# A change to a kernel

A Trainium2 kernel in Tile. Each change is traced through the code before it is run; then its result is given, and at the end why.

## The inputs

From the reference program:

~~~python
D_MODEL = 1024
BATCH = 1
SEQ = 512
DEPTH = 1
GRID_W = 64
CTX_LEN = 256
N_MIX_GROUPS = 4
D_GROUP = D_MODEL // N_MIX_GROUPS
D_MIX = N_MIX_GROUPS * D_GROUP
A_HEADS = 4
A_QK = 32
A_V = D_GROUP // A_HEADS
Q_BLOCK = 128
ROPE_BASE = 10000.0
B_HEADS = 4
B_DIM = D_GROUP // B_HEADS
WIN_R = 8
WIN_C = 16
POOL_SIZES = (2, 4, 8, 16)
POOL_CH = D_GROUP // len(POOL_SIZES)
HY_CH = D_GROUP
HY_ORDER = 2
HY_SHORT = 3
HY_BANDS = 16
HY_EMB = 1 + 2 * HY_BANDS
HY_HIDDEN = 64
HY_SIN_FREQ = 1.0
HY_MIN_DECAY = math.log(1e-2) / 1.5
HY_MAX_DECAY = math.log(1e-2) / 0.3
D_IN = 2 * A_HEADS * 2 * A_QK + A_HEADS * A_V + 3 * B_HEADS * B_DIM + D_GROUP + (HY_ORDER + 1) * HY_CH
N_EXPERTS = 16
N_EXPERT_GROUPS = 4
TOPK_GROUPS = 1
TOP_K = 2
D_EXPERT = 512
EPS = 1e-6
kernel_name = 'hybrid_diffusion_parallel_heads_moe'
F32 = jnp.float32
_drawn_inputs = setup_inputs
def setup_inputs(seed: int = 0) -> dict:
    key = jax.random.key(seed)
    ks = iter(jax.random.split(key, 40))
    def nrm(shape, s):
        return s * jax.random.normal(next(ks), shape, F32)
    return {
        'x': nrm((BATCH, SEQ, D_MODEL), 1.0),
        'c': nrm((BATCH, D_MODEL), 1.0),
        'ctx': nrm((BATCH, CTX_LEN, D_MODEL), 1.0),
        'c_ctx': nrm((D_MODEL,), 1.0),
        'norm1_g': 1.0 + nrm((DEPTH, D_MODEL), 0.1),
        'norm2_g': 1.0 + nrm((DEPTH, D_MODEL), 0.1),
        'ada_w': nrm((DEPTH, D_MODEL, 6 * D_MODEL), 0.5 * D_MODEL ** -0.5),
        'ada_b': nrm((DEPTH, 6 * D_MODEL), 0.02),
        'w_in': nrm((DEPTH, D_MODEL, D_IN), D_MODEL ** -0.5),
        'w_out': nrm((DEPTH, D_MIX, D_MODEL), D_MIX ** -0.5),
        'a_lambda': nrm((DEPTH, 4, A_QK), 0.1),
        'a_subln_g': 1.0 + nrm((DEPTH, A_V), 0.1),
        'b_rpb': nrm((DEPTH, B_HEADS, 2 * WIN_R - 1, 2 * WIN_C - 1), 0.1),
        'pool_w': nrm((DEPTH, len(POOL_SIZES), POOL_CH, POOL_CH), POOL_CH ** -0.5),
        'pool_scale': 1.0 + nrm((DEPTH, D_GROUP), 0.1),
        'hy_short_w': nrm((DEPTH, HY_SHORT, (HY_ORDER + 1) * HY_CH), 0.5),
        'hy_short_b': nrm((DEPTH, (HY_ORDER + 1) * HY_CH), 0.02),
        'hy_f_w1': nrm((DEPTH, HY_EMB, HY_HIDDEN), HY_EMB ** -0.5),
        'hy_f_b1': nrm((DEPTH, HY_HIDDEN), 0.1),
        'hy_f_w2': nrm((DEPTH, HY_HIDDEN, HY_HIDDEN), HY_HIDDEN ** -0.5),
        'hy_f_b2': nrm((DEPTH, HY_HIDDEN), 0.1),
        'hy_f_w3': nrm((DEPTH, HY_HIDDEN, HY_ORDER * 2 * HY_CH), HY_HIDDEN ** -0.5),
        'hy_f_b3': nrm((DEPTH, HY_ORDER * 2 * HY_CH), 0.1),
        'hy_skip': nrm((DEPTH, HY_ORDER, HY_CH), 0.5),
        'router_w': nrm((D_MODEL, N_EXPERTS), D_MODEL ** -0.5),
        'router_b': nrm((N_EXPERTS,), 0.01),
        'moe_w1': nrm((DEPTH, N_EXPERTS, D_MODEL, D_EXPERT), D_MODEL ** -0.5),
        'moe_w3': nrm((DEPTH, N_EXPERTS, D_MODEL, D_EXPERT), D_MODEL ** -0.5),
        'moe_w2': nrm((DEPTH, N_EXPERTS, D_EXPERT, D_MODEL), D_EXPERT ** -0.5),
        'final_g': 1.0 + nrm((D_MODEL,), 0.1),
    }
def setup_inputs(seed=0):
    import zlib
    import numpy as np
    out = dict(_drawn_inputs(seed))
    spreads = {}
    factors = {'a_lambda': 8.0, 'b_rpb': 32.416, 'a_subln_g': 3.203, 'pool_scale': 3.227}
    for name, (base, spread) in spreads.items():
        noise = np.random.default_rng([zlib.crc32(name.encode()), seed]).standard_normal(out[name].shape)
        drawn = base * np.exp(spread * noise) if base else spread * noise
        out[name] = jnp.asarray(drawn.astype(out[name].dtype))
    for name, factor in factors.items():
        out[name] = (out[name] * factor).astype(out[name].dtype)
    return out
~~~

## The kernel

This version passes the check below. Parts that the changes do not touch are left out, as marked.

~~~python
import math
from contextlib import ExitStack
import concourse.bass as bass
import concourse.tile as tile
from concourse import mybir
from concourse._compat import with_exitstack
F32 = mybir.dt.float32
F32R = mybir.dt.float32r
I32 = mybir.dt.int32
AF = mybir.ActivationFunctionType
ALU = mybir.AluOpType
AX = mybir.AxisListType
PSUM = bass.MemoryType.PSUM
DRAM = bass.MemoryType.DRAM
S = 512
# ... lines 16 to 30 left out
C_ID, C_ROT, C_BONE, C_ONES, C_LT = 0, 128, 256, 384, 512
# ... lines 32 to 41 left out
def tile_hybrid_block(ctx, tc, ins, out):
    nc = tc.nc
    V, A, G, T, SY = nc.vector, nc.scalar, nc.gpsimd, nc.tensor, nc.sync
# ... lines 45 to 50 left out
    def classes(pool, *sizes):
        def get(shape, dt, name, bufs=None):
            n = 4 * math.prod(shape[1:])
            for size, cnt in sizes:
                if n <= size:
                    return pool.tile(shape, dt, tag=f"c{size}", name=name, bufs=cnt)
            raise ValueError(name)
        return get
# ... lines 59 to 64 left out
        T.matmul(ps, a[0], b[0], start=start, stop=False)
        T.matmul(ps, a[0], b[1], start=False, stop=False)
        T.matmul(ps, a[1], b[0], start=False, stop=stop)
# ... lines 68 to 73 left out
    dr = ctx.enter_context(tc.tile_pool(name="dr", bufs=1, space=DRAM))
    NRAW, NWH = 2, 2
    class Weights:
        def __init__(self, srcs, ahead=2, tags=("raw",)):
            self.srcs, self.ahead, self.tags = srcs, ahead, tags
            self.raw, self.hi, self.ld, self.n = {}, {}, {}, 0
        def load(self, upto):
            for i in range(len(self.raw), min(upto, len(self.srcs))):
# ... lines 82 to 84 left out
                self.ld[i] = SY.dma_start(t, self.srcs[i][0])
                self.raw[i] = t
        def split(self, upto):
            for i in range(len(self.hi), min(upto, len(self.srcs))):
                self.load(i + 1)
                if not self.srcs[i][1]:
# ... lines 91 to 94 left out
                if len(self.srcs[i]) > 2:
                    self.srcs[i][2](self.raw[i])
                split(hi, lo, self.raw[i], self.srcs[i][1])
                self.hi[i] = [hi, lo]
        def next(self):
            self.n += 1
            return self.get(self.n - 1)
        def get(self, i):
            self.load(i + 1 + self.ahead)
            self.split(i + 1)
            if self.hi[i] is None:
                return self.raw[i]
            return self.hi[i]
    def behind(ins, first, sync=True):
        kind = mybir.DependencyClass.Sync if sync else mybir.DependencyClass.NoSync
        tc.add_manual_dep(ins.ins, first.ins.name, mybir.DependencyInfo(kind, mybir.DependencyReason.DATA),
# ... lines 111 to 127 left out
    SY.dma_start(cvec, ins["cc"])
    ca = cst.tile([128, NC_A], F32, name="ca")
    SY.dma_start(ca, ins["ca"])
    ident = ca[:, C_ID:C_ID + 128]
    rotp = ca[:, C_ROT:C_ROT + 128]
    bone = ca[:, C_BONE:C_BONE + 128]
    ones = ca[:, C_ONES:C_ONES + 128]
# ... lines 135 to 139 left out
    vec = cst.tile([128, ins["vec"].shape[1]], F32, name="vec")
    SY.dma_start(vec, ins["vec"])
# ... lines 142 to 147 left out
    G.dma_start(w1s, ins["hw1"])
    w2s = cst.tile([64, 66], F32, name="w2s")
    G.dma_start(w2s, ins["hw2"])
    epsb = cst.tile([128, 1], F32, name="epsb")
    V.memset(epsb, EPS)
    xd, cd = ins["x"], ins["ctx"]
# ... lines 154 to 161 left out
    rowd = dr.tile([4, 1024], F32, name="rowd")
# ... lines 163 to 166 left out
    def xbank(name, shape=(128, 512)):
        return psx.tile(list(shape), F32, tag="x", name=name, bufs=2)
    def jbank(name, shape=(128, 512)):
        return psx.tile(list(shape), F32, tag="j", name=name, bufs=2)
    def tbank(name, shape=(128, 512)):
        return pst.tile(list(shape), F32, tag="t", name=name, bufs=4)
    W1 = Weights([(ins["ada1"][c], None) for c in range(8)], ahead=5, tags=("raw", "wh", "wl"))
    htp, htp_s = open_pool("htp", "right")
    def hslot(i, shape, name):
        return htp.tile(shape, F32R, tag=f"h{i}", name=name, bufs=1)
# ... lines 177 to 179 left out
        A.activation(dst, ssq, AF.Sqrt, scale=1.0 / n, bias=epsb)
        V.reciprocal(dst, dst)
    def load_x(src, nt, first=None):
        xs = []
        for j in range(nt):
            t = t1.tile([128, 1024], F32, tag="xin", name="xin", bufs=6)
            d = SY.dma_start(t, src[j * 128:(j + 1) * 128, :])
            if first is not None:
                behind(d, first, False)
            xs.append(t)
# ... lines 190 to 203 left out
    SY.dma_start(zt, ins["zt"])
    w3s = fw([65, 1024], F32, "w3s")
    SY.dma_start(w3s, ins["hw3"])
    dec = fw([128, 4, 256], F32, "dec")
    SY.dma_start(dec, ins["dec"])
# ... lines 209 to 212 left out
    SY.dma_start(skp, ins["skip"].partition_broadcast(128))
    dftf = [[dftp.tile([128, 2, 4, 128], F32R, name=f"fwd{ft}{q}") for q in range(2)] for ft in range(2)]
    def sine(dst, p, bias):
        u = fw([64, 512], F32, "su")
        k = fw([64, 512], F32, "sk")
        V.tensor_scalar(u, p, bias, None, op0=ALU.add)
        V.tensor_scalar(k, u, TWO_PI_INV, MAGIC, op0=ALU.mult, op1=ALU.add)
        V.tensor_scalar(k, k, MAGIC, None, op0=ALU.subtract)
        V.scalar_tensor_tensor(u, k, -PI_A, u, op0=ALU.mult, op1=ALU.add)
        V.scalar_tensor_tensor(u, k, -PI_B, u, op0=ALU.mult, op1=ALU.add)
        V.scalar_tensor_tensor(u, k, -PI_C, u, op0=ALU.mult, op1=ALU.add)
        V.tensor_scalar(u, u, PI_MAX, -PI_MAX, op0=ALU.min, op1=ALU.max)
        A.activation(dst, u, AF.Sin)
    def filters():
        p = xbank("f1", (64, 512))
        T.matmul(p, w1s, zt, start=True, stop=True)
# ... lines 229 to 232 left out
        p = xbank("f2", (64, 512))
# ... lines 234 to 238 left out
        for n in range(2):
            hh = fw([128, 4, 2, 256], F32, "hh")
            sqs = fw([128, 2, 256], F32, "sqs")
            for j in range(4):
                p = xbank("f3")
                T.matmul(p, h2[:, j * 128:(j + 1) * 128], w3s[:, n * 512:(n + 1) * 512], start=True, stop=True)
                V.tensor_tensor(hh[:, j], p.rearrange("p (a c) -> p a c", a=2),
                                dec[:, j, None, :].to_broadcast([128, 2, 256]), op=ALU.mult)
# ... lines 247 to 250 left out
                if n == 0 and j in (1, 2):
                    for q in range(2):
                        behind(G.dma_start(dftf[j - 1][q], ins["dftf"][:, j - 1, q]), W1.ld[LD_D])
# ... lines 254 to 261 left out
            ss = xbank("ss", (128, 256))
            for dd in range(2):
                T.matmul(ss, ones, sqs[:, dd, :], start=(dd == 0), stop=(dd == 1))
# ... lines 265 to 268 left out
            for ft in range(2):
                fwd = dftf[ft]
                pk = []
                for m in range(4):
                    p = xbank("fk", (128, 256))
                    for st in range(2):
                        j = (m % 2) * 2 + st
                        mm3(p, [w[:, st, m, :] for w in fwd], [w[:, j] for w in hsp["s" if m < 2 else "d"]],
                            st == 0, st == 1)
                    if m % 2 == 0:
                        t2 = fw([128, 2, 256], F32, "fk")
                        pk.append(t2)
                    V.tensor_tensor(t2[:, m % 2], p, rn, op=ALU.mult)
                    if m == 0:
                        V.scalar_tensor_tensor(t2[:, 0], skp[:, n], 1.0 / 512.0, t2[:, 0], op0=ALU.mult, op1=ALU.add)
                    yield m % 2
                k = fw([128, 4, 256], F32, "kt")
                G.tensor_add(k[:, 0, :], pk[0][:, 0], pk[0][:, 1])
                G.tensor_add(k[:, 1, :], pk[1][:, 0], pk[1][:, 1])
                G.tensor_sub(k[:, 2, :], pk[0][:, 0], pk[0][:, 1])
                G.tensor_sub(k[:, 3, :], pk[1][:, 1], pk[1][:, 0])
# ... lines 290 to 295 stand in the diff
    sel = cst.tile([34, 2], F32, name="sel")
    V.memset(sel, 0.0)
    for q in (0, 32):
        V.tensor_copy(sel[q:q + 2], ident[q:q + 2, q:q + 2])
    adr = [t1.tile([34, 256], F32, name=f"adr{i}") for i in range(2)]
    for t in adr:
        V.memset(t, 0.0)
    def ada1():
        for c in range(8):
            wv = W1.next().rearrange("p (k n) -> p k n", k=8)
            p = jbank("ad", (34, 256))
            for k in range(8):
                q = k % 2 * 32
                T.matmul(p[q:q + 2], sl[:, k, :], wv[:, k, :], start=(k < 2), stop=(k >= 6))
            r = adr[c % 2]
# ... lines 311 to 315 left out
        V.tensor_tensor(md, pm, adab[:, :, None].to_broadcast([128, 16, 2]), op=ALU.add)
        V.tensor_scalar_add(m1, md[:, 8:16, :], 1.0)
        V.tensor_tensor(m1, m1, n1g[:, :, None].to_broadcast([128, 8, 2]), op=ALU.mult)
    def modulate(xs, vi):
        nt = len(xs)
        n = nt * 128
        for k in range(8):
            p = tbank("xt")
            for j in range(nt):
                T.transpose(p[:, j * 128:(j + 1) * 128], xs[j][:, k * 128:(k + 1) * 128], ident)
# ... lines 326 to 331 left out
            V.tensor_scalar(hf[:, :n], p[:, :n], m1[:, k, vi:vi + 1], md[:, k, vi:vi + 1], op0=ALU.mult, op1=ALU.add)
            (G if k % 2 else V).tensor_sub(lo, hf[:, :n], f(hi))
            yield
    flt = filters()
    def some(g, n):
        for _ in range(n):
            next(g, None)
    some(flt, 3)
    norm_x(xs_l)
    ad1 = ada1()
    some(ad1, 4)
    some(flt, 5)
    run(ad1)
    hT = [[hslot(q * 2 + i, [128, 4, 512], f"ht{q}{i}") for i in range(2)] for q in range(2)]
    hC = [hslot(4 + q, [128, 8, 256], f"hc{q}") for q in range(2)]
    xs_c = load_x(cd, 2, W1.ld[7])
    run(modulate(xs_l, 0))
    norm_x(xs_c)
# ... lines 350 to 378 stand in the diff
    for g, nx in zip(GS, GS[1:] + (None,)):
        if nx is not None:
            at[nx] = len(srcs)
            srcs.append((ins["w_in"][nx], G))
        ada_at[g] = [ada_seq.pop(0) for _ in range(ADA_N.get(g, 0))]
# ... lines 384 to 393 stand in the diff
            t = t.rearrange("p (k n) -> p k n", k=4)
            g = gb["g1"][:, None, half * 512:(half + 1) * 512].to_broadcast([128, 4, 512])
            V.tensor_tensor(t, t, g, op=ALU.mult)
        return go
    gb = {}
    srcs += [(ins["w_out"][half * 2 + kh], G, gate_w(half)) for kh in (1, 0) for half in range(2)]
    W2 = Weights(srcs)
    acc_of = {}
    fins = []
    def flush():
        while fins:
            ada_fin(*fins.pop())
    def mid(g, get):
        k = GS.index(g) + 1
# ... lines 408 to 419 stand in the diff
        return [t.rearrange("p (k n) -> p k n", k=8) for t in w]
    def proj_T(g, with_ctx, use, get=None):
        w = proj_w(g)
        for m in range(2):
            pl = jbank("pl")
            for k in range(8):
                mm3(pl, [t[:, k, m * 128:(m + 1) * 128] for t in w], [hT[q][k // 4][:, k % 4, :] for q in range(2)],
                    k == 0, k == 7)
                if k % 2 == 1:
                    yield
            pc = None
            if with_ctx:
                pc = jbank("pc", (128, 256))
                for k in range(8):
# ... lines 434 to 437 left out
            if m == 0:
                mid(g, get)
            use(m, pl, pc)
    def proj_N(g, use, get):
        w = proj_w(g)
        for j in range(6):
            p = jbank("pn", (128, 256))
# ... lines 445 to 450 left out
            if j == 2:
                mid(g, get)
            use(j, p)
    mixt, put = {}, []
    def put_mix(get, kt_, src):
# ... lines 456 to 459 left out
        put.append(kt_)
        t = get([128, 2, 512], F32R, "mx")
        split(t[:, 0], t[:, 1], src)
        SY.dma_start(mixd[kt_ // 2, :, :, kt_ % 2, :], f(t[:]))
# ... lines 464 to 474 left out
    def use_aqk(dst, rope, scale=1.0):
        def use(m, pl, pc):
# ... lines 477 to 480 left out
            t = pw([128, 512], F32, "at")
# ... lines 482 to 490 left out
            for i in range(2):
                SY.dma_start(dst[i, m * 128:(m + 1) * 128, :], f(qs[:, i, :n]))
        return use
    def put_v(dst, get):
        def use(j, p):
            t = get([128, 256], F32, "bvs")
            (A.copy if j % 2 else V.tensor_copy)(t, p)
            SY.dma_start(dst[j * 128:(j + 1) * 128, :], t)
        return use
    def projA():
        rope = pw([128, 2, 512], F32, "rope")
        G.dma_start(rope, ins["rope"])
# ... lines 503 to 515 left out
    def short_conv(u, g, m, pl):
# ... lines 517 to 519 left out
        A.activation(u, hb, AF.Identity, scale=shw[:, 6 + ct:7 + ct], bias=shb[:, ct:ct + 1])
        V.scalar_tensor_tensor(u[:, 1:512], hb[:, 0:511], shw[:, ct:ct + 1], u[:, 1:512], op0=ALU.mult, op1=ALU.add)
        V.scalar_tensor_tensor(u[:, 0:511], hb[:, 1:512], shw[:, 12 + ct:13 + ct], u[:, 0:511], op0=ALU.mult,
                               op1=ALU.add)
    def tr_time(u):
        p = sbank("ut")
        uu = u.rearrange("p (s q) -> p s q", q=2)
        for j in range(4):
            T.transpose(p[:, j * 128:(j + 1) * 128], uu[:, (j % 2) * 128:(j % 2) * 128 + 128, j // 2], ident)
# ... lines 529 to 542 left out
    for par in range(2):
        for q in range(2):
            G.dma_start(dfti[par][q], ins["dfti"][:, par, q])
    def spectra(n, src, ys, n0, n1):
        for ft in range(2):
            fwd = dftf[ft]
            K = hw([128, 4, 256], F32, "kt")
            SY.dma_start(K, kspec[n, ft])
            bank = xbank if ft == 0 else sbank
            pe, po = bank("pe"), bank("po")
            for par, pp in ((0, pe), (1, po)):
                for cs in range(2):
                    for st in range(2):
                        mm3(pp[:, cs * 256:(cs + 1) * 256],
                            [w[:, st, cs * 2 + par, :] for w in fwd],
# ... lines 558 to 585 left out
            ys.append(y)
            if ft == 1:
                yield n1 - n1 // 2
    def hyconv():
# ... lines 590 to 592 left out
        for par in range(2):
            p = xbank("pz")
            gi = dfti[par]
            for st in range(2):
                for ft in range(2):
                    for cs in range(2):
                        mm3(p[:, st * 256:(st + 1) * 256],
                            [gi[q][:, ft, cs, st * 128:(st + 1) * 128] for q in range(2)],
                            [ys[ft][:, q, par * 2 + cs, :] for q in range(2)],
                            ft == 0 and cs == 0, ft == 1 and cs == 1)
# ... lines 603 to 608 left out
        for m in range(2):
            p = xbank("py")
            for par in range(2):
                for ft in range(2):
                    for cs in range(2):
                        mm3(p[:, par * 256:(par + 1) * 256],
                            [ys[ft][:, q, par * 2 + cs, m * 128:(m + 1) * 128] for q in range(2)],
                            [dfti[par][q][:, ft, cs, :] for q in range(2)],
                            ft == 0 and cs == 0, ft == 1 and cs == 1)
            o = hw([128, 512], F32, "mo")
            for par in range(2):
                V.tensor_tensor(o.rearrange("p (c q r) -> p q r c", q=2, r=8)[:, par],
                                p[:, par * 256:(par + 1) * 256].rearrange("p (r c) -> p r c", r=8),
                                x2c[:, m, :].rearrange("p (r c q) -> p q r c", r=8, q=2)[:, par], op=ALU.mult)
# ... lines 623 to 637 left out
    SY.dma_start(gb["g1"], rowd[0].partition_broadcast(128))
# ... lines 639 to 643 left out
    def attnA():
        avs = aw([128, 6, 256], F32, "av")
        SY.dma_start(avs, avd.rearrange("(j p) c -> p j c", p=128))
        tiles = [(h, qt) for h in range(4) for qt in range(4)]
        qk, ss, st = {}, {}, {}
        def load(h):
            qs = aw([96, 2, 512], F32R, "qst")
            ks = aw([96, 2, 768], F32R, "kst")
            for cmp in range(2):
                r0 = h * 64 + cmp * 32
                for i, (qi, ki) in enumerate(((0, 0), (1, 0), (0, 1))):
                    SY.dma_start(f(qs[i * 32:(i + 1) * 32, cmp, :]), qd[qi, r0:r0 + 32, :])
                    SY.dma_start(f(ks[i * 32:(i + 1) * 32, cmp, :]), kd[ki, r0:r0 + 32, :])
# ... lines 657 to 664 left out
        def av(h, qp, aT):
            po = xbank("poA", (128, 256))
# ... lines 667 to 670 left out
        def soft(ti, h, qt):
# ... lines 672 to 675 left out
            for cmp in range(2):
                s = ss.pop((h, qt, cmp))
# ... lines 678 to 680 left out
                if ti + 1 < 16:
                    scores(*tiles[ti + 1], cmp)
# ... lines 683 to 688 left out
            V.scalar_tensor_tensor(a, e[:, 1, :], l[:, 1:2], a, op0=ALU.mult, op1=ALU.add)
            prob[h, qt] = a
            yield 1
        def outp(h, qt):
            a = prob.pop((h, qt))
# ... lines 694 to 699 left out
            for g in range(2):
                n = 4 if g == 0 else 2
                p = xbank("tA", (128, n * 128))
                for i in range(n):
                    c = g * 4 + i
                    T.transpose(p[:, i * 128:(i + 1) * 128], a[:, c * 128:(c + 1) * 128], ident)
# ... lines 706 to 712 left out
            if qt == 3 and h % 2 == 1:
# ... lines 714 to 717 left out
                p = xbank("msA")
# ... lines 719 to 722 left out
                V.tensor_scalar(o2, o2, sub_g, 0.8, op0=ALU.mult, op1=ALU.mult)
# ... lines 724 to 729 left out
        for ti, (h, qt) in enumerate(tiles):
            yield from soft(ti, h, qt)
            if ti >= LAG:
                yield from outp(*tiles[ti - LAG])
        for ti in range(16 - LAG, 16):
            yield from outp(*tiles[ti])
# ... lines 736 to 749 left out
        A.activation(q, pl, AF.Copy, scale=-0.125)
# ... lines 751 to 754 left out
    G.dma_start(icn, ins["icnt"])
    pwt = cst.tile([128, 2, 128], F32, name="pwt")
    G.dma_start(pwt, ins["poolw"])
    late = []
    def use_pool(m, pl, pc):
# ... lines 760 to 769 left out
            G.tensor_mul(sm[0:64], s2[0:64, PAD:PAD + 512], icn[0:64, 0, :])
            G.tensor_add(s4[64:128, 2:527], s2[64:128, 1:526], s2[64:128, 3:528])
            G.tensor_mul(sm[64:128], s4[64:128, PAD:PAD + 512], icn[64:128, 0, :])
        else:
            G.tensor_add(s4[:, 2:527], s2[:, 1:526], s2[:, 3:528])
            G.tensor_add(s2[:, 4:525], s4[:, 2:523], s4[:, 6:527])
            G.tensor_mul(sm[0:64], s2[0:64, PAD:PAD + 512], icn[0:64, 1, :])
            G.tensor_add(s4[64:128, 8:520], s2[64:128, 4:516], s2[64:128, 12:524])
            G.tensor_mul(sm[64:128], s4[64:128, PAD:PAD + 512], icn[64:128, 1, :])
        G.tensor_sub(sm, sm, ub[:, PAD:PAD + 512])
        def fin():
            p = jbank("pp")
            T.matmul(p, pwt[:, m, :], sm, start=True, stop=True)
            o = pw([128, 512], F32, "po")
            A.activation(o.rearrange("p (c r) -> p r c", r=8), p.rearrange("p (r c) -> p r c", r=8), AF.Copy,
# ... lines 785 to 794 stand in the diff
        for i, _ in enumerate(proj_N(5, put_v(bvd, pw), pw)):
            if i in (2, 3):
                late.pop(0)()
            yield
# ... lines 799 to 805 stand in the diff
        pw_s.close()
        htp_s.close()
        rel["rt"], _s = open_pool("rt", "right")
        ctx.enter_context(_s)
        rel["r2"], rel["r2_s"] = open_pool("r2", "right")
        for g in range(2):
            mixt[g] = rel["r2"].tile([128, 2, 2, 512], F32R, tag="r2", name=f"mix{g}", bufs=2)
        for kt_ in put:
            if kt_ < 4:
                G.dma_start(f(mixt[kt_ // 2][:, :, kt_ % 2]), mixd[kt_ // 2, :, :, kt_ % 2])
        bp_, rel["bp"] = open_pool("bp", "right")
        def bw(shape, dt, name, n):
            return bp_.tile(shape, dt, tag=name, name=name, bufs=n)
        far = [bw([128, 2, 512], F32R, "bq", 1), bw([128, 2, 768], F32R, "bk", 1)]
        bvs = [(bw([128, 6, 128], F32, "bv", 2), bw([128, 3, 128], F32, "bvx", 2)) for _ in range(2)]
        b1 = [bw([128, 4, 256], F32, "bias", 2) for _ in range(2)]
        e1 = bw([128, 4, 256], F32, "eT", NET)
        o1 = bw([128, 512], F32, "oB", 2)
        tiles = [(h, qt) for h in range(4) for qt in range(4)]
        ld, sB, st = {}, {}, {}
        def load(hp):
            if hp == 0:
                bk, bq = near["bk"], near["bq"]
            else:
                bq, bk = far
                SY.dma_start(f(bk[:]), bkd)
                SY.dma_start(f(bq[:]), bqd)
            bv, bvx = bvs[hp]
            cs_ = slice(hp * 128, hp * 128 + 128)
            SY.dma_start(bv, bvd[:, cs_].rearrange("(j p) c -> p j c", p=128))
            SY.dma_start(bvx, bvd[64:448, cs_].rearrange("(j p) c -> p j c", p=128))
            ld[hp] = (bq, bk, bv, bvx)
        def load_bias(h):
            bias = b1[h] if h < 2 else bw([128, 4, 256], F32, "bias", 2)
            SY.dma_start(bias, ins["bias"][h])
            ld["b", h] = bias
        def scores(h, qt):
            bq, bk, _, _ = ld[h // 2]
            rr = slice((h % 2) * 64, (h % 2) * 64 + 64)
            p = jbank("sB")
# ... lines 846 to 854 left out
        for ti, (h, qt) in enumerate(tiles):
            if qt == LQ and h + 1 < 4:
                load_bias(h + 1)
            if ti == LT:
                load(1)
            if qt == 0 and h % 2 == 0:
                st["os"] = o1 if h == 0 else bw([128, 512], F32, "oB", 2)
            _, _, bv, bvx = ld[h // 2]
            bias = ld["b", h]
            p = sB.pop((h, qt))
            e = bw([128, 512], F32, "eB", NEB)
            ml = cst.tile([128, 4], F32, tag="ml", name="ml", bufs=6)
            V.tensor_sub(e[:, :256], p[:, :256], bias[:, qt, :])
            A.copy(e[:, 256:], p[:, 256:])
            V.tensor_reduce(ml[:, 0:1], e, axis=AX.X, op=ALU.min)
            A.activation(e, e, AF.Exp, scale=-1.0, bias=ml[:, 0:1], accum_out=ml[:, 1:2])
            V.reciprocal(ml[:, 1:2], ml[:, 1:2])
            A.activation(e, e, AF.Copy, scale=ml[:, 1:2])
            yield 1
# ... lines 874 to 886 stand in the diff
            eT = st["eT"]
            p = xbank("tB")
            for i in range(4):
                T.transpose(p[:, i * 128:(i + 1) * 128], e[:, i * 128:(i + 1) * 128], ident)
            (A.copy if ti % 2 else V.tensor_copy)(eT[:, :, qq * 128:qq * 128 + 128],
                                                  p.rearrange("p (c q) -> p c q", q=128))
            if qq == 1:
                yield 1
                qp = qt // 2
                po = xbank("poB", (128, 256))
                for i in range(2):
                    T.matmul(po, bv[:, 4 + i, :], eT[:, 2 + i, :], start=(i == 0), stop=False)
                for q2 in range(2):
                    qt_ = qp * 2 + q2
                    for i in range(2):
# ... lines 902 to 909 left out
    def load_mix(pool, g):
        mixt[g] = pool.tile([128, 2, 2, 512], F32R, name=f"mix{g}")
        SY.dma_start(f(mixt[g][:]), mixd[g])
# ... lines 913 to 917 left out
    for n in attnA():
        acc_ += n * RATE
        while acc_ >= 1:
# ... lines 921 to 931 left out
    def wo_unit(w, half, j, kh, ks):
        p = psb.tile([128, 512], F32, tag="w", name="pw", bufs=4)
        for k in ks:
            mt = mixt[kh * 2 + k // 2]
            mm3(p, [mt[:, q, k % 2, j * 128:(j + 1) * 128] for q in range(2)],
                [w[q].rearrange("p (k n) -> p k n", k=4)[:, k, :] for q in range(2)], k == ks[0], k == ks[-1])
        xv = xl[j][:, half * 512:(half + 1) * 512]
        V.tensor_add(xv, p, xv)
    w2 = []
    def wout1():
        for g in (3, 2):
            load_mix(wd_, g)
        for j in range(4):
            SY.dma_start(xl[j], xd[j * 128:(j + 1) * 128, :])
        SY.dma_start(rw, ins["rw"])
        SY.dma_start(n2b, ins["n2g"].partition_broadcast(128))
# ... lines 948 to 950 left out
        for half in range(2):
            w = W2.next()
            for j in range(4):
                wo_unit(w, half, j, 1, (2, 3, 0, 1))
                yield
        for half in range(2):
            w2.append(W2.next())
            for j in range(4):
                wo_unit(w2[half], half, j, 0, (0, 1, 2))
# ... lines 960 to 973 left out
    def brow(i, name):
        t = we([128, 1024], F32, name)
        SY.dma_start(t, rowd[i].partition_broadcast(128))
# ... lines 977 to 979 left out
    V.scalar_tensor_tensor(mcol[:, 1], mcol[:, 1], 1.0, n2c, op0=ALU.add, op1=ALU.mult)
    rwb = we([128, 8, 16], F32, "rwb")
    V.tensor_tensor(rwb, rw, mcol[:, 0, :, None].to_broadcast([128, 8, 16]), op=ALU.mult)
# ... lines 983 to 985 left out
    p = jbank("b16", (128, 16))
    T.matmul(p, ones, rsum, start=True, stop=True)
    A.copy(b16, p)
    rw2 = rt_.tile([128, 8, 16], F32, name="rw2")
    V.tensor_tensor(rw2, rw, mcol[:, 1, :, None].to_broadcast([128, 8, 16]), op=ALU.mult)
    sh2b, sc2b = brow(1, "sh2b"), brow(2, "sc2b")
    V.scalar_tensor_tensor(sc2b, sc2b, 1.0, n2b, op0=ALU.add, op1=ALU.mult)
    plT = {}
    def rlogit(j, half):
        p = psb.tile([128, 512], F32, tag="w", name="tH", bufs=4)
        for i in range(4):
            k = half * 4 + i
            T.transpose(p[:, i * 128:(i + 1) * 128], xl[j][:, k * 128:(k + 1) * 128], ident)
        ht = we([128, 4, 128], F32, "htr")
        A.copy(ht, p.rearrange("p (c q) -> p c q", q=128))
        if half == 0:
            plT[j] = jbank("plT", (16, 128))
        for i in range(4):
            k = half * 4 + i
            T.matmul(plT[j], rw2[:, k, :], ht[:, i, :], start=(k == 0), stop=(k == 7))
    put_h = {}
    def rnorm(j):
# ... lines 1008 to 1010 left out
        A.activation(s1, xv, AF.Square, accum_out=r)
# ... lines 1012 to 1014 left out
        p = xbank("pl2", (128, 16))
        T.transpose(p, lt, ident[0:16, 0:16])
        V.scalar_tensor_tensor(lg[:, j, :], p, r, b16, op0=ALU.mult, op1=ALU.add)
        G.dma_start(xld[j * 128:(j + 1) * 128, :], xv)
        hl = we([128, 1024], F32, "hl")
        for n in range(2):
            cs_ = slice(n * 512, n * 512 + 512)
            V.scalar_tensor_tensor(hl[:, cs_], xv[:, cs_], r, sc2b[:, cs_], op0=ALU.mult, op1=ALU.mult)
# ... lines 1023 to 1026 left out
    units = [(j, half) for j in range(4) for half in range(2)]
    for n, (j, half) in enumerate(units):
        wo_unit(w2[half], half, j, 0, (3,))
        if n > 0:
            rlogit(*units[n - 1])
            if half == 0:
# ... lines 1033 to 1049 left out
    b4 = lambda t: t[:, None, :].to_broadcast([128, 4, 16])
    mx = small([128, 4, 1], "r_mx")
    V.tensor_reduce(mx, lg, axis=AX.X, op=ALU.max)
    sco = small([128, 4, 16], "r_sc")
    V.tensor_tensor(sco, lg, mx.to_broadcast([128, 4, 16]), op=ALU.subtract)
# ... lines 1055 to 1058 left out
    V.tensor_reduce(mx, sco, axis=AX.X, op=ALU.add)
    V.reciprocal(mx, mx)
    V.tensor_tensor(sco, sco, mx.to_broadcast([128, 4, 16]), op=ALU.mult)
    sel = small([128, 4, 16], "r_sel")
    V.tensor_tensor(sel, sco, b4(rbias), op=ALU.add)
# ... lines 1064 to 1069 left out
    V.tensor_reduce(fl(gs), pr, axis=AX.X, op=ALU.max)
    def ranks(dst, src, n, nm):
        t = small([128, n, 4, 2, 4], "rk" + nm)
        o = src[:, :, None, :].to_broadcast([128, n, 4, 4])
        m = src[:, :, :, None].to_broadcast([128, n, 4, 4])
        V.tensor_tensor(t[:, :, :, 0, :], o, m, op=ALU.is_equal)
        V.tensor_tensor(t[:, :, :, 1, :], o, m, op=ALU.is_gt)
        V.tensor_tensor(t[:, :, :, 0, :], t[:, :, :, 0, :], bef[:, None].to_broadcast([128, n, 4, 4]), op=ALU.mult)
# ... lines 1078 to 1085 left out
    for k in range(2):
        V.scalar_tensor_tensor(jg(oh[:, k]), jg(erk), float(k), gm.to_broadcast([128, 16, 4]), op0=ALU.is_equal,
                               op1=ALU.mult)
    M = small([128, 4, 16], "r_M")
    V.tensor_add(M, oh[:, 0], oh[:, 1])
    pc_ = xbank("pcnt", (128, 64))
    T.matmul(pc_, ones, fl(M), start=True, stop=True)
    pp_ = xbank("ppos", (128, 64))
    T.matmul(pp_, ltri, fl(M), start=True, stop=True)
# ... lines 1095 to 1098 left out
    V.scalar_tensor_tensor(key, cnt, 16.0, ekey, op0=ALU.mult, op1=ALU.add)
    cmp_ = small([128, 16, 16], "r_cmp")
    V.tensor_tensor(cmp_, key[:, None, :].to_broadcast([128, 16, 16]),
                    key[:, :, None].to_broadcast([128, 16, 16]), op=ALU.is_gt)
    rk = small([128, 16], "r_rk")
    V.tensor_reduce(rk, cmp_, axis=AX.X, op=ALU.add)
# ... lines 1105 to 1108 left out
    V.tensor_scalar(un, rk, ND_LO - 0.5, -3.0, op0=ALU.is_gt, op1=ALU.mult)
# ... lines 1110 to 1121 left out
    def place(get, base, op):
        s_ = get([128, 4, 16], F32, "p_s")
        v_ = get([128, 4, 16], F32, "p_v")
        V.scalar_tensor_tensor(s_, pos, 1.0 / 128.0, b4(base), op0=ALU.mult, op1=ALU.add)
        V.scalar_tensor_tensor(v_, pos, -1.0 / 64.0, b4(un), op0=ALU.mult, op1=op)
        V.tensor_mul(s_, s_, v_)
        t_ = get([128, 2, 4, 16], F32, "p_t")
        V.tensor_tensor(t_, oh, s_[:, None].to_broadcast([128, 2, 4, 16]), op=ALU.mult)
        sk = get([128, 8], F32, "p_sk")
        V.tensor_reduce(sk.rearrange("p (k j) -> p k j", k=2), t_, axis=AX.X, op=ALU.add)
        q_ = get([128, 8], F32, "p_q")
        V.tensor_scalar(q_, sk, MAGIC, None, op0=ALU.add)
        V.tensor_scalar(q_, q_, MAGIC, None, op0=ALU.subtract)
        r_ = get([128, 8], F32, "p_r")
        V.tensor_sub(r_, sk, q_)
        V.tensor_scalar(r_, r_, 128.0, 128.0 * HALF, op0=ALU.mult, op1=ALU.add)
        return q_, r_
    def spread(ohp, q_, r_, msk, k4, nt):
        o = V.tensor_tensor(ohp[:, k4], iota[:, None, :].to_broadcast([128, 4, 128]),
                        r_[:, k4, None].to_broadcast([128, 4, 128]), op=ALU.is_equal)
        V.tensor_tensor(msk[:, k4], iota[:, None, 0:nt].to_broadcast([128, 4, nt]),
                        q_[:, k4, None].to_broadcast([128, 4, nt]), op=ALU.is_equal)
        return o
    def lookup(p, ohp, oht, msk, val, k4, after=None, vafter=None):
        nt, nv = msk.shape[2], val.shape[2]
        o = V.tensor_tensor(oht[:, k4], msk[:, k4, None, :].to_broadcast([128, 4, nv, nt]),
                        val[:, k4, :, None].to_broadcast([128, 4, nv, nt]), op=ALU.mult)
# ... lines 1149 to 1161 left out
    pid = xbank("pid", (128, 1, NS))
# ... lines 1163 to 1167 left out
    V.tensor_scalar(ids, pid, OOB, None, op0=ALU.add)
    NXG = 2
    order = [0, 1, 2, 8, 3, 9, 10, 4, 11, 5, 12, 6, 13, 7, 14, 15]
    tiles = []
    for s in order:
        for q in range(2 if ND_LO <= s < ND_LO + ND else 1):
            col = s + q + (s > ND_LO) + (s > ND_LO + 1)
            tiles.append((s, q, s < ND_LO or s >= NE - NSM or (s == ND_LO + 1 and q == 1), col))
# ... lines 1176 to 1181 left out
        return G.indirect_dma_start(out=xg[0:rows], out_offset=None, in_=hld[:, :],
                                    in_offset=bass.IndirectOffsetOnAxis(ap=tab["ids"][0:rows, 0, tix:tix + 1], axis=0),
                                    bounds_check=511, oob_is_err=False)
# ... lines 1185 to 1188 left out
    behind(V.tensor_tensor(tt, oh, sco[:, None].to_broadcast([128, 2, 4, 16]), op=ALU.mult), crit, False)
    V.tensor_reduce(gate, tt, axis=AX.X, op=ALU.add)
# ... lines 1191 to 1193 left out
    V.tensor_tensor(gate, gate, gsum[:, None, :].to_broadcast([128, 2, 4]), op=ALU.mult)
# ... lines 1195 to 1200 left out
    pgt = jbank("pgt", (128, 2, NS))
# ... lines 1202 to 1207 left out
    behind(V.tensor_tensor(cmp_, rk[:, None, :].to_broadcast([128, 16, 16]),
                           iota[:, 0:16, None].to_broadcast([128, 16, 16]), op=ALU.is_equal), crit, False)
    V.tensor_tensor(cmp_, cmp_, iota[:, None, 0:16].to_broadcast([128, 16, 16]), op=ALU.mult)
    eos = small([128, 16], "r_eos")
    V.tensor_reduce(eos, cmp_, axis=AX.X, op=ALU.add)
# ... lines 1213 to 1215 left out
    behind(V.tensor_scalar(cap, un, -64.0, None, op0=ALU.mult), crit, False)
# ... lines 1217 to 1219 left out
    V.tensor_scalar(nx, cd, 0.5, None, op0=ALU.is_gt)
    for th in (128.5, 256.5, 384.5):
        V.scalar_tensor_tensor(nx, cd, th, nx, op0=ALU.is_gt, op1=ALU.add)
# ... lines 1223 to 1225 left out
    V.tensor_tensor_scan(xi, nx, zz, 0.0, op0=ALU.add, op1=ALU.add)
# ... lines 1227 to 1240 left out
    mw = ins["moe_w"]
    mwr = mw.rearrange("e c p n -> (e c p) n")
    g2b = rb_.tile([128, 1024], F32, tag="gb", name="g2b", bufs=1)
    SY.dma_start(g2b, rowd[3].partition_broadcast(128))
    def x_prep(xg, get, small=False):
        r = 64 if small else 128
        xT = get([128, 8, r], F32, "xT")
        for g in range(2):
            p = psm.tile([128, 4, r], F32, tag="tp", name="tpx", bufs=2)
            for i in range(4):
                k = g * 4 + i
                T.transpose(p[:, i, :], xg[0:r, k * 128:(k + 1) * 128], ident[0:r, 0:r])
# ... lines 1253 to 1257 left out
    def R(key, ins):
        rec.setdefault(key, ins)
        return ins
# ... lines 1261 to 1270 left out
    def up(st, c, w):
        if c == 0:
            tag, n = st.get("pt", ("h", 2))
# ... lines 1274 to 1278 left out
    def act(st, tix, get):
        ph = st["ph"]
        r = 128
        if st["small"]:
            r = 64
            sb = get([64, 2, 512], F32, "hsum")
# ... lines 1285 to 1288 left out
        hs = get([r, 512], F32, "hs")
        z = "z" if st is sts[-1] else "-"
        R("si" + z, A.activation(hs, ph[:, 0], AF.Silu))
        R("st" + z, V.scalar_tensor_tensor(hs, hs, tab["gsl"][0:r, tix:tix + 1], ph[:, 1], op0=ALU.mult, op1=ALU.mult))
        st["hs"] = hs
    def act_t(st, get):
        r = 64 if st["small"] else 128
        p = psm.tile([128, 4, r], F32, tag="tp", name="tph", bufs=2)
        for i in range(4):
            R("xt%d" % i + ("z" if st is sts[-1] else "-"),
              T.transpose(p[:, i, :], st["hs"][:, i * 128:(i + 1) * 128], ident[0:r, 0:r]))
        z = "z" if st is sts[-1] else "-"
        st["hx"] = get([128, 4, r], F32, "hx")
# ... lines 1302 to 1313 left out
                st["py"] = [p[:, 0], psm.tile([128, 512], F32, tag="tp", name="y1", bufs=2)]
# ... lines 1315 to 1330 left out
    def finish(st, tix, get, parts=1):
        r = 64 if st["small"] else 128
        ysb = get([r, 1024], F32, "ysb")
# ... lines 1334 to 1343 left out
        G.indirect_dma_start(out=xld[:, :],
                             out_offset=bass.IndirectOffsetOnAxis(ap=tab["ids"][0:r, 0, tix:tix + 1], axis=0),
                             in_=ysb, in_offset=None, bounds_check=511, oob_is_err=False, compute_op=ALU.add)
    AHEAD = 3
    LAST = 2
    of = lambda s: [t for t, x in enumerate(tiles) if x[0] == s]
# ... lines 1350 to 1361 left out
    for i, (t, c) in enumerate(steps):
        k = (tiles[t][0], c)
        if k not in chunks:
            chunks.append(k)
# ... lines 1366 to 1368 left out
    def paced(ins):
        if len(flight) >= 3:
            tc.add_manual_dep(ins.ins, flight[-3].ins.name,
                              mybir.DependencyInfo(mybir.DependencyClass.Sync, mybir.DependencyReason.DATA),
                              reason="loads in flight")
        flight.append(ins)
# ... lines 1375 to 1386 left out
    def load_w(t, s, c):
        if s < 2:
            src = mw[s, c]
        else:
            if s not in eids:
                eids[s] = SY.value_load(eosi[0:1, s:s + 1], min_val=0, max_val=NE - 1)
            src = mw[bass.ds(eids[s], 1), c].rearrange("e p n -> p (e n)")
        if (s, c) not in byc:
            paced(SY.dma_start(t, src))
            return
        src = mw[bass.ds(eids[s], 1), 4:6].rearrange("e c p (k n) -> p (e c) k n", k=2)
        for cs_ in cuts((s, c)):
            o = (c - 4) * 512
            for i in range(2):
                ld = SY.dma_start(k4v(t)[:, 2 * i:2 * i + 2, cs_], src[:, i, :, o + cs_.start:o + cs_.stop])
            flight.append(ld)
# ... lines 1403 to 1412 left out
    def ensure(k, i):
        while k not in raws or (len(raws) < len(chunks) and
# ... lines 1415 to 1429 left out
    V.tensor_copy(dup, ident[:, None, 0:64].to_broadcast([128, 2, 64]))
# ... lines 1431 to 1443 left out
    def dense_oh():
        t = mo_.tile([128, NDN, 512], F32R, tag="xg", name="ohd", bufs=NXG)
        for i in range(NDN):
            ohd.append(t[:, i])
# ... lines 1448 to 1450 left out
    def dense_y(st, get, n, cs):
        if n == 0:
            st["yd"] = [get([64, 1024], F32, "ysb"), get([128, 1024], F32R, "yhi")]
        for c in cs:
# ... lines 1455 to 1476 left out
    for i, (t, c) in enumerate(steps):
# ... lines 1478 to 1480 left out
        while prepped[0] < len(tiles) and first[prepped[0]] <= i + AHEAD:
# ... lines 1482 to 1503 left out
    half = lambda t, i: t[:, (i % 2) * 1024:(i % 2) * 1024 + 1024]
    big, n = [], len(chunks)
    while len(big) < 5:
        if ring[n % NS_][0] not in (rc_, wsp):
            big.append(ring_tile(n, "fin"))
        n += 1
    xvs = [half(big[j // 2], j) for j in range(4)]
    os_ = [half(big[2 + j // 2], j) for j in range(4)]
    fg = half(big[4], 0)
    r0 = [cst.tile([128, 2], F32, name=f"xr{j}") for j in range(4)]
    SY.dma_start(fg, ins["fg"].partition_broadcast(128))
    def last(skip=0):
        for j in range(4):
            o = SY.dma_start(xvs[j], xld[j * 128:(j + 1) * 128, :])
            if j == 0:
                behind(o, flight[-1], False)
        for n in range(2):
# ... lines 1521 to 1523 left out
            for j in range(4):
# ... lines 1525 to 1534 left out
                R(f"t{j}", V.scalar_tensor_tensor(o[:, H[1]], xv[:, H[1]], r, fg[:, H[1]], op0=ALU.mult, op1=ALU.mult))
                for h in H:
                    SY.dma_start(out[j * 128:(j + 1) * 128, h], o[:, h])
# ... lines 1538 to 1548 left out
    with tc.If(nxv > 0):
# ... lines 1550 to 1559 left out
        for i in range(6):
            V.tensor_scalar(wi[:, :, i], xe, 768.0, 128.0 * i, op0=ALU.mult, op1=ALU.add)
        V.tensor_tensor(wi, wi, tokid[:, 0:1, None].to_broadcast([128, NX, 6]), op=ALU.add)
# ... lines 1563 to 1566 left out
        V.scalar_tensor_tensor(xb, cap, -1.0 / 128.0, xb, op0=ALU.mult, op1=ALU.add)
# ... lines 1568 to 1572 left out
        for nm, val in (("i", vid), ("g", vg)):
# ... lines 1574 to 1579 left out
            px.append(p)
# ... lines 1581 to 1609 left out
def _consts():
# ... lines 1611 to 1637 left out
    row = (t_of // 64).astype(f32)
    col = (t_of % 64).astype(f32)
    ang = np.concatenate([row[:, None] * inv, col[:, None] * inv], axis=-1).astype(f32)
    cs = np.stack([np.cos(ang), np.sin(ang)], 0).astype(f32)
    c["rope"] = np.ascontiguousarray(cs[:, :, i % 16].transpose(2, 0, 1))
# ... lines 1643 to 1656 left out
    wo = 2 * np.pi * (2 * s + 1)[:, None] * fr[None, :] / 1024
    mats = [np.cos(we), np.cos(wo), np.sin(we), np.sin(wo), np.cos(we).T, np.sin(we).T]
# ... lines 1659 to 1667 left out
    ti = np.arange(S)
    for w in (2, 4, 8, 16):
        cnt.append(np.clip(ti + w // 2, 0, S) - np.clip(ti - w // 2, 0, S))
# ... lines 1671 to 1673 left out
def _layout(inp):
# ... lines 1675 to 1702 left out
    d["ada2"] = ada[:, 2048:].reshape(4, 2, 128, 4, 1024).transpose(3, 0, 2, 1, 4).reshape(4, 4, 128, 2048)
    d["adab2"] = g["ada_b"][0, 2048:].reshape(4, 1024)
    d["w_in"] = g["w_in"][0].reshape(8, 128, 10, 256).transpose(2, 1, 0, 3).reshape(10, 128, 2048)
    d["w_out"] = g["w_out"][0].reshape(2, 4, 128, 2, 512).transpose(3, 0, 2, 1, 4).reshape(4, 128, 2048)
# ... lines 1707 to 1752 left out
~~~

## The check

Each version is built for the chip and then run in the instruction-level simulator with its race detector on. The run must end, and the outputs must be finite and agree with the reference within bounds. A version can fail by a data race, a semaphore race, a deadlock, NaN or inf, wrong values, a read of memory that it has not written, or a refusal by the build. The simulator fills memory that was never written with NaN and refuses most reads of bytes that still belong to an earlier tile. Tile gives a tile its slot at its first write; tiles of one tag take their slots in the order in which the code first writes them, while other ready work may be reordered; a deadlock over slots is found when the kernel is built.

## Change 1, to the kernel above

~~~diff
--- before.py
+++ after.py
@@ -290,6 +290,8 @@
                 G.dma_start(kspec[n, ft], k)
     sl = cst.tile([128, 8, 2], F32, name="sl")
     A.activation(sl, cvec, AF.Silu)
+    sl32 = htp.tile([128, 8, 32], F32, name="sl32")
+    V.tensor_copy(sl32, sl[:, :, 0:1].to_broadcast([128, 8, 32]))
     pm = pst.tile([128, 16, 2], F32, tag="t", name="pm", bufs=4)
     md = cst.tile([128, 16, 2], F32, name="md")
     m1 = cst.tile([128, 8, 2], F32, name="m1")
@@ -350,29 +352,32 @@
     run(modulate(xs_c, 1))
     t1_s.close()
     sbank = tbank
-    def ada_acc(get, i):
-        acc = get([128, 1024], F32, "acc") if get else htp.tile([128, 1024], F32, tag="acc", name="acc", bufs=1)
-        G.memset(acc, 0.0)
-        SY.dma_start(acc[0:1, :], ins["adab2"][i:i + 1, :])
+    def ada_acc(i):
+        acc = htp.tile([64, 512], F32, tag="acc", name="acc", bufs=1)
+        V.memset(acc, 0.0)
+        for q in range(2):
+            SY.dma_start(acc[q * 32:q * 32 + 1, :], ins["adab2"][i:i + 1, q * 512:(q + 1) * 512])
         return acc
-    def ada_step(t, acc, c):
-        for k in range(2):
-            V.scalar_tensor_tensor(acc, t[:, k * 1024:(k + 1) * 1024], sl[:, c * 2 + k, 0:1], acc, op0=ALU.mult,
-                                   op1=ALU.add)
+    def ada_steps(cs, ts, acc):
+        p = xbank("ad2", (64, 512))
+        n = len(cs) * 2
+        for e in range(n):
+            t = ts[e // 2][:, (e % 2) * 1024:(e % 2) * 1024 + 1024]
+            w = sl32[:, cs[e // 2] * 2 + e % 2, :]
+            for q in range(2):
+                T.matmul(p[q * 32:q * 32 + 32], w, t[:, q * 512:(q + 1) * 512], start=(e == 0), stop=(e == n - 1))
+        V.tensor_add(acc, p, acc)
     mcol = cst.tile([128, 2, 8], F32, name="mcol")
     def ada_fin(i, acc):
         for q in range(2):
-            p = jbank("mr", (1, 512))
-            T.matmul(p, ones[:, 0:1], acc[:, q * 512:(q + 1) * 512], start=True, stop=True)
-            V.tensor_copy(acc[0:1, q * 512:(q + 1) * 512], p)
-        A.dma_start(rowd[i:i + 1, :], acc[0:1, :])
+            A.dma_start(rowd[i:i + 1, q * 512:(q + 1) * 512], acc[q * 32:q * 32 + 1, :])
         if i in (1, 2):
-            p = jbank("rcol", (128, 8))
-            for k in range(8):
-                T.transpose(p[:, k:k + 1], acc[0:1, k * 128:(k + 1) * 128], ident[0:1, 0:1])
-            V.tensor_copy(mcol[:, i - 1], p)
+            p = xbank("rcol", (128, 4, 2))
+            for k in range(4):
+                T.matmul(p[:, k, :], acc[:, k * 128:(k + 1) * 128], ident[0:64, 0:64:32], start=True, stop=True)
+            V.tensor_copy(mcol[:, i - 1].rearrange("p (q k) -> p k q", q=2), p)
     GS = (1, 0, 9, 7, 8, 2, 4, 6, 5, 3)
-    ADA_N = {1: 1, 0: 1, 9: 1, 7: 2, 8: 2, 2: 2, 4: 2, 6: 2, 5: 2, 3: 1}
+    ADA_N = {0: 2, 9: 2, 7: 2, 8: 2, 2: 2, 4: 2, 6: 2, 5: 2}
     ada_seq = [(i, c) for i in range(4) for c in range(4)]
     ada_at = {}
     srcs, at = [(ins["w_in"][GS[0]], G)], {GS[0]: 0}
@@ -384,10 +389,6 @@
         for i, c in ada_at[g]:
             at[i, c] = len(srcs)
             srcs.append((ins["ada2"][i, c], None))
-    rest = [(i, c) for i, c in ada_seq]
-    for i, c in rest:
-        at[i, c] = len(srcs)
-        srcs.append((ins["ada2"][i, c], None))
     at["wo"] = len(srcs)
     def gate_w(half):
         def go(t):
@@ -408,12 +409,16 @@
         flush()
         if k < len(GS):
             W2.split(at[GS[k]] + 1)
-        for i, c in ada_at[g]:
-            if c == 0:
+        seq = list(ada_at[g])
+        while seq:
+            i = seq[0][0]
+            cs = [c for i_, c in seq if i_ == i]
+            seq = seq[len(cs):]
+            if cs[0] == 0:
                 flush()
-                acc_of[i] = ada_acc(None, i)
-            ada_step(W2.get(at[i, c]), acc_of[i], c)
-            if c == 3:
+                acc_of[i] = ada_acc(i)
+            ada_steps(cs, [W2.get(at[i, c]) for c in cs], acc_of[i])
+            if cs[-1] == 3:
                 fins.append((i, acc_of[i]))
     def proj_w(g):
         w = W2.get(at[g])
@@ -785,10 +790,6 @@
                          scale=psc[:, m:m + 1])
             put_mix(pw, 4 + m, o)
         late.append(fin)
-    a2 = lambda i: [(ins["ada2"][i, c], None) for c in range(4)]
-    ad = a2(0) + a2(1) + a2(2) + a2(3)
-    wo = [(ins["w_out"][half * 2 + kh], G) for kh in (1, 0) for half in range(2)]
-    pin = lambda g: [(ins["w_in"][g], G)]
     def projB():
         yield from proj_T(4, True, use_bk, pw)
         yield from proj_T(6, False, use_pool, pw)
@@ -799,7 +800,6 @@
         yield from proj_T(3, False, use_bq, pw)
         flush()
         W2.n = at["wo"]
-    R0, RK = 0, 1
     LQ, LT = 2, 5
     NET, NEB = 2, 5
     def attnB():
@@ -874,13 +874,6 @@
             if ti + 2 < 16:
                 scores(*tiles[ti + 2])
             yield 1
-            if rest and ti >= R0 and ti % RK == 0:
-                i, c = rest.pop(0)
-                if c == 0:
-                    acc_of[i] = ada_acc(lambda s, d, n: bw(s, d, n, 1), i)
-                ada_step(W2.get(at[i, c]), acc_of[i], c)
-                if not rest:
-                    fins.append((i, acc_of[i]))
             qq = qt % 2
             if qq == 0:
                 st["eT"] = e1 if ti == 0 else bw([128, 4, 256], F32, "eT", NET)
~~~

### Trace

1. Hunks in order.
- H1: new tile `sl32` [128,8,32] F32 in `htp`, 1 KiB per partition, a VectorE broadcast copy of `sl[:, :, 0:1]`.
- H2a: `ada_acc` makes `acc` [64,512], tag "acc", bufs=1. The memset moves to V. Two SY DMAs write partitions 0 and 32.
- H2b: `ada_steps` replaces `ada_step`. It uses PSUM `xbank("ad2", (64,512))` (tag "x", bufs=2), matmuls into `p[0:32]` and `p[32:64]`, and a V add into `acc`.
- H2c: `ada_fin` loses the ones-matmul. Two A DMAs go to `rowd`. `rcol` moves from tag "j" to tag "x", shape (128,4,2), four matmuls, one copy into `mcol`.
- H2d: `ADA_N` becomes 2 for each of eight groups.
- H3: `rest` is removed.
- H4: `mid` fetches all chunks of one row `i` by `W2.get`, then calls `ada_steps`.
- H5, H6: unused lambdas and `R0, RK` are removed.
- H7: the `rest` block in `attnB` is removed.

2. Counts. The old `ADA_N` sums to 1+1+1+2·6+1 = 16, and the new one to 8·2 = 16. So `ada_seq` is emptied in both, `rest` was already empty, and H3 and H7 remove no instruction and no wait. New assignment: g0 (0,0),(0,1); g9 (0,2),(0,3); g7, g8 row 1; g2, g4 row 2; g6, g5 row 3. Groups 1 and 3 get `[]`, and `while seq` does nothing there. Each `cs` is [0,1] or [2,3].

3. Source indices. `srcs`: 0 w1, 1 w0, 2 w9, 3 and 4 ada(0,0..1), 5 w7, 6 and 7 ada(0,2..3), 8 w8, 9 and 10, 11 w2, and so on up to w3 at 23, ada(3,2..3) at 24 and 25, and `w_out` from 26.

4. Raw ring lifetime. `W2 = Weights(srcs)` has `ahead=2`, `tags=("raw",)`, and `NRAW, NWH = 2, 2`. The allocation at lines 82 to 84 is left out, so the tie between `NRAW` and the slot count of "raw" is not printed. It is read here as two slots, from the name and the default tag.
- `mid(0)`: `W2.split(at[9]+1)` = `split(3)` splits raw2. `get(3)` calls `load(3+1+2)` = `load(6)`, so raw3, raw4 and raw5 are issued. `get(4)` calls `load(7)` and issues raw6. Both calls run inside the list comprehension, before `ada_steps`.
- With two slots, raw3 takes raw1's slot after its split, and raw4 takes raw2's. raw5 needs raw3's readers done, and raw6 needs raw4's.
- Question: do the readers of raw3 or raw4 depend on raw5 or raw6? They are the matmuls e=0..3, which need raw3, raw4, `sl32` and an "x" slot. raw3 and raw4 are live together, which is exactly two slots. Neither depends on raw5.
- `split(i+1)` in `get(4)` is `split(5)`, covering source 4 only, which like source 3 is unsplit (`None`). raw5 is first read in `mid(9)`, after these matmuls in code order.
- The old code also issued loads whose slot was freed by a later-traced reader: `get(i)` loads i+2 before the caller reads raw i. The new depth is one further, and the chain still has no back edge through data.

5. SY neighbours. `acc_of[i] = ada_acc(i)` is traced before the two `get` calls, and its DMAs depend only on the V memset and the "acc" slot. The matmuls do not read `acc`. Only `V.tensor_add(acc, p, acc)` does. A load of raw6 pending on a slot therefore holds nothing that the matmuls need. The last trip, `mid(5)`, gets 24 and 25 and issues loads up to 27 (`w_out`), which are freed by the same four-step group. No cycle forms here.

6. "acc" slot, bufs=1. Row 0 is finished in `mid(9)` and appended to `fins`. `mid(7)` begins with `flush()`, which traces `ada_fin(0)` before `ada_acc(1)` writes the slot. Row 3 is flushed in `mid(3)` or by the `flush()` in `projB`, before `htp_s.close()` in `attnB`. `sl32` has its last reader in `mid(5)`, also before that close.

7. PSUM accumulation in `ad2`. 512 fp32 values are 2048 bytes, one bank. Order: e=0 q=0 start, e=0 q=1 start, then e=1..3 without start, with stop at e=3. Question: does the second start clear the first group's bits? The Trainium skill, PSUM — Partial Sum Buffer, states that a first matmul clears the bank only on the quadrants it writes, and that groups in different quadrants are independent. It also warns that disjoint partitions within one quadrant are not enough. Here `p[q * 32:q * 32 + 32]` covers exactly quadrant 0 or quadrant 1, with M=32. Both matmuls use the same row tile (K=128 from partition 0) and different column tiles, which that page allows in one bank. All 64×512 values are written before the add reads them.

8. Values. `ada2` is laid out [i, c, p, kk, n], with row k = c·2+kk of 128 and chunk width 2048. `t` picks kk = e%2, and `w` picks `cs[e//2]*2 + e%2`. For cs=[2,3] and e=3 this gives k=7 and the second half of chunk 3, which match. Every one of the 32 output rows equals the sum over p of `sl[p,k,0]·W[p,n]`. Partition q·32 also carries the bias for columns q·512 onward, added once at cs=[0,1]. `rowd[i, q*512:(q+1)*512]` takes exactly that partition. The memset covers all of `acc`, so no NaN enters.

9. The V add has one PSUM input and one SBUF input, both starting at partition 0, fp32, which is legal. The `sl32` copy reads `sl`, written by the activation two lines above.

10. `rcol`. lhsT is `acc[:, k*128:(k+1)*128]`, [64,128], and rhs is `ident[0:64, 0:64:32]`, [64,2], with columns 0 and 32. Then out[m,j] = acc[32j, k·128+m] = row[j·512+k·128+m]. `"p (q k) -> p k q"` with q=2 places it at `mcol` index q·4+k, whose column is (q·4+k)·128+m. For k=3, q=1 the index is 7 and the column is 896+m, as in the old layout. Each matmul is a complete group, and a later start clears bits but not data. Each output is two fp32 values, 8-byte aligned.

11. Tag "x", bufs=2. `ad2` is released by the add in the same call and `rcol` by its copy, with no `yield` in between. A slot cycle needs two "x" tiles held across a `mid` call by an interleaved generator. In the printed lines of `filters`, each "f3" and "fk" `p` is consumed before `yield`, and `spectra` takes `pe, po` from "x" at ft=0. Its lines 558 to 585 and the interleaving driver are left out. The only printed yield there is under `ft == 1`, where `sbank` is used.

12. Space. `acc` shrinks from 4 KiB to 2 KiB and `sl32` adds 1 KiB, so `htp` is 1 KiB smaller.

13. Weighing. No printed line yields a fault. The riskiest new access is the pair of interleaved groups in `ad2`, closed by `p[q * 32:q * 32 + 32]`. The two raw tiles live at once fit the ring of `NRAW` = 2. The residual risk is a slot deadlock on "x" or "raw" through unseen lines. The forecast is a pass.

Verdict before the run: it passes the check (chance of passing: 70 in 100).

### Result

The version passed the check. It also gave the right result on a Trainium2 chip.

## Why change 1 passed

A near version failed with a data race:

~~~text
PsumBankConflict: PSUM bank conflict (core 0): PE WRITE(rcol_1599) and the earlier PE WRITE(rcol_1599) both use PSUM bank 0, partitions 0-31, and nothing orders them: the earlier instruction is PE instruction #798 and engine PE is only synchronized with PE instructions through #722. PSUM collision: two Tensor Engine matmuls from different row tiles (stationary operands at SBUF partitions 0 and 32, tiling mode 32x128) write the same PSUM bank quadrant (partitions 0-127 and 0-127) without ordering. The PE array runs different row tiles of one tiling mode concurrently; on trn2 this is NRT error 1004 (PSUM_COLLISION) at 4 or more fp32 columns per matmul and silently wrong sums at 1-2 columns.
[cut]
~~~

From that version to this one:

~~~diff
--- before.py
+++ after.py
@@ -373,9 +373,8 @@
             A.dma_start(rowd[i:i + 1, q * 512:(q + 1) * 512], acc[q * 32:q * 32 + 1, :])
         if i in (1, 2):
-            p = xbank("rcol", (128, 8))
-            for k in range(8):
-                q = k // 4 * 32
-                T.transpose(p[:, k:k + 1], acc[q:q + 1, k % 4 * 128:k % 4 * 128 + 128], ident[q:q + 1, q:q + 1])
-            V.tensor_copy(mcol[:, i - 1], p)
+            p = xbank("rcol", (128, 4, 2))
+            for k in range(4):
+                T.matmul(p[:, k, :], acc[:, k * 128:(k + 1) * 128], ident[0:64, 0:64:32], start=True, stop=True)
+            V.tensor_copy(mcol[:, i - 1].rearrange("p (q k) -> p k q", q=2), p)
     GS = (1, 0, 9, 7, 8, 2, 4, 6, 5, 3)
     ADA_N = {0: 2, 9: 2, 7: 2, 8: 2, 2: 2, 4: 2, 6: 2, 5: 2}
~~~

The place most open to failure is `rcol` in `ada_fin`. After the change the row is split over partitions 0 and 32 of `acc`, and both halves land as columns of one PSUM tile, hence in one bank.

The near version did this with eight transposes of `acc[q:q + 1, ...]`, q being 0 for k=0..3 and 32 for k=4..7. These are two row tiles writing partitions 0-127 of one bank. The message states the rule: matmuls from different row tiles of one tiling mode, "stationary operands at SBUF partitions 0 and 32", run concurrently and may not share a bank quadrant without ordering. The Trainium skill, PSUM — Partial Sum Buffer, agrees and gives silently wrong sums at 1-2 columns; each transpose wrote one. With operands at partitions 0 and 32 and one `rcol` tile named twice, the pair is a k<4 transpose and a k≥4 one. That version on a chip: not run. The kernel before the change also ran eight transposes into `rcol`, but all read `acc[0:1, ...]`, one row tile.

The passing line is `T.matmul(p[:, k, :], acc[:, k * 128:(k + 1) * 128], ident[0:64, 0:64:32], start=True, stop=True)`. All four matmuls take 64 partitions from partition 0, one row tile, and identity columns 0 and 32 select the two halves. `V.memset(acc, 0.0)` keeps the other 62 partitions finite, so the zeros of `ident` cancel them.

The trace in hindsight. The risk that the near version shows was not examined. Step 10 checked the indices and start flags of `rcol` but never its row tiles; step 7 applied that rule to `ad2` only. Step 13 ranked `ad2` riskiest, while the observed collision lay in `rcol`. Steps 7, 8 and 10 carried the forecast, and their counts hold on recount. One detail of step 4 is false: raw3 is not issued by `get(3)`, because `proj_w(0)` has already called `W2.get(at[g])` with index 1, that is `load(4)`; `get(3)` issues raw4 and raw5 only. The slot argument does not change. Step 4 rested on a guess of two "raw" slots, and step 11 on left-out lines of `spectra` and its driver. The build and run settle both: no slot deadlock on "raw" or "x".

To carry over. When several matmuls or transposes write one PSUM tile, list the SBUF start partition of each one's operands: starts of 0 and 32 are different row tiles and, in one tiling mode, must not share a bank quadrant unordered. Repeat this for every such tile once data has been spread over more partitions.
